# A change to a kernel

A Trainium2 kernel in raw Bass. Each change is traced through the code before it is run; then its result is given, and at the end why.

## The inputs

From the reference program:

~~~python
D_MODEL = 1024
BATCH = 1
SEQ = 512
DEPTH = 2
DEC_BATCH = 8
DEC_SEQ = 8
PAST_LEN = 256
PAGE_SIZE = 128
EPS = 1e-6
DN_HEADS = 4
DN_HEAD_DIM = 128
DN_WIDTH = DN_HEADS * DN_HEAD_DIM
CONV_WIDTH = 4
DN_CHUNK = 64
SWA_GROUPS = ((128, 1), (512, 4), (2048, 16))
N_SWA_GROUPS = len(SWA_GROUPS)
SWA_HEADS = 4
SWA_HEAD_DIM = 64
SWA_WIDTH = N_SWA_GROUPS * SWA_HEADS * SWA_HEAD_DIM
SWA_OUT = SWA_HEADS * SWA_HEAD_DIM
SWA_BLOCK = 128
ROPE_THETA = 10000.0
POOL_WINDOWS = (2, 4, 8, 16)
N_POOL_GROUPS = len(POOL_WINDOWS)
POOL_GROUP = 384
POOL_WIDTH = N_POOL_GROUPS * POOL_GROUP
POOL_BUF = max(POOL_WINDOWS) - 1
N_BRANCH = 3
IN_SIZES = (3 * DN_WIDTH, DN_WIDTH, DN_HEADS, DN_HEADS, 3 * SWA_WIDTH, POOL_WIDTH, N_BRANCH * D_MODEL)
IN_COLS = sum(IN_SIZES)
PEER_KEYS = 128
PEER_EXPERTS = PEER_KEYS * PEER_KEYS
PEER_HEADS = 8
PEER_TOPK = 16
PEER_DKEY = 256
PEER_BLOCK = 128
kernel_name = "hybrid_deltanet_dilated_pool_peer_step"
~~~

The reference program's inputs, by name, type and shape:

~~~text
x_prompt: float32 [1, 512, 1024]
x_sample: float32 [8, 8, 1024]
state_delta: float32 [2, 8, 4, 128, 128]
state_conv: float32 [2, 8, 3, 1536]
cache_win0: float32 [2, 8, 128, 2, 4, 64]
cache_win1: float32 [2, 8, 256, 2, 4, 64]
cache_win2: float32 [2, 8, 256, 2, 4, 64]
state_pool: float32 [2, 8, 15, 1536]
norm_mix: float32 [2, 1024]
w_in: float32 [2, 1024, 8968]
conv_w: float32 [2, 4, 1536]
a_log: float32 [2, 4]
dt_bias: float32 [2, 4]
dn_norm: float32 [2, 128]
w_pool: float32 [2, 4, 384, 384]
pool_scale: float32 [2, 1536]
w_branch: float32 [2, 2304, 1024]
w_out: float32 [2, 1024, 1024]
norm_ffn: float32 [2, 1024]
peer_query: float32 [2, 1024, 2048]
peer_subkeys: float32 [2, 2, 128, 128]
peer_up: float32 [2, 16384, 1024]
peer_down: float32 [2, 16384, 1024]
norm_final: float32 [1024]
~~~

## The kernel

This version passes the check below. Parts that the changes do not touch are left out, as marked.

~~~python
import itertools
import math
import numpy as np
from contextlib import ExitStack
import concourse.bass as bass
from concourse import mybir
F32 = mybir.dt.float32
U32 = mybir.dt.uint32
ALU = mybir.AluOpType
ACT = mybir.ActivationFunctionType
AX = mybir.AxisListType
D = 1024
DEPTH = 2
SEQ, NB, NT = 512, 8, 8
PAST = 256
EPS = 1e-6
H, HD = 4, 128
# ... lines 18 to 20 left out
SLOTS, SD = 4, 64
# ... lines 22 to 30 left out
KEYS, PH, TOPK = 128, 8, 16
EXPERTS = KEYS * KEYS
NQ = PH * 2
P = 128
TILES = 5
KT = D // P
NS = NB * NT
TOK = SEQ + NS
HALF = TOK // 2
ROWS = [P, P, P, P, NS]
# ... lines 41 to 47 left out
_at = 0
# ... lines 49 to 75 left out
    for _, dil in GROUPS[1:]:
# ... lines 77 to 81 left out
    for _, dil in GROUPS[1:]:
        seg.append((PAST + t - np.arange(PAST)[None]) % dil == 0)
    k = np.arange(32)[None]
    for _, dil in GROUPS:
# ... lines 86 to 97 left out
    first = 32 * (token % 32 // NT) + token % NT
# ... lines 99 to 132 left out
        self.summed = make("summed")
# ... lines 134 to 145 left out
        self.added = experts("added")
# ... lines 147 to 154 left out
        self.x_half = experts("x_half")
        self.square_half = experts("square_half")
        self.y_stored = experts("y_stored")
        self.downs_done = experts("downs_done")
        self.gelus = experts("gelus")
        self.weighted = experts("weighted")
        self.diagonal = experts("diagonal")
        self.x_copied = experts("x_copied")
# ... lines 163 to 214 left out
AT_MIX, AT_LATE, AT_WORK = 0, 8192, 16384
# ... lines 216 to 218 left out
        self.nc, self.at, self.end = nc, at, end
    def __call__(self, name, shape, dt=F32):
        at = self.at
# ... lines 222 to 238 left out
def table(g, name, rows=P):
    o, n = CONST[name]
    return g.consts[0:rows, o:o + n]
def ident(g, rows=P):
    return table(g, "ident", rows)[:, 0:rows]
def layer(ap, l):
    names = " ".join(f"d{i}" for i in range(len(ap.shape) - 1))
    first = names.split(" ")[0]
# ... lines 247 to 251 left out
    for first, last in g.runs[1 - g.turn]:
        pool.sem_clear(range(first, last + 1))
def clear_single(pool, runs):
    for first, last in runs:
# ... lines 256 to 259 left out
    sb = places.inner.above()
    rows = sb("rows", [P, TILES, D])
    gam, junk, ss = sb("gam", [P, D]), sb("junk", [P, D]), sb("ss", [P, 8])
# ... lines 263 to 342 left out
        last = nc.tensor.matmul(part_b(g, u), weights(k), rhs(k)[:, HALF:TOK], start=k == 0, stop=k == nk - 1)
# ... lines 344 to 352 left out
def load_slabs(sp, g, ring, sources, ahead=0):
# ... lines 354 to 372 left out
        sb = g.space(AT_LATE)
# ... lines 374 to 377 left out
        self.ring = self.inner("ring", [P, 2, 4096])
# ... lines 379 to 430 left out
                        last = nc.tensor.matmul(g.ps[0:ROWS[n], 6, n * 8:n * 8 + 8], parts[:, cols(n)], table(g, "fold"), start=True, stop=True)
# ... lines 432 to 540 left out
def delta_chunks(nc, g, t, o, l, zT, cc, vecs, ab, heads, gb, sb, slab):
# ... lines 542 to 553 left out
    row = lambda a, n: a[0:ROWS[n], n, :].rearrange("p (h d) -> p h d", h=H)
    bank = lambda b, r, w: g.ps[0:r, b, 0:H * w].rearrange("p (h c) -> p h c", h=H)
# ... lines 556 to 574 left out
    with nc.Block() as block:
# ... lines 576 to 607 left out
            def update(n, j):
                r = ROWS[n]
                if j == 0:
                    pe.wait_ge(s.masked, made((n, j)))
                else:
                    pe.wait_ge(s.act_a, mixed((n, j)))
                    pe.wait_ge(s.started, n + 1)
                    if j > 1:
                        pe.wait_ge(s.dve_a, mixed((n, j - 1)))
                if j < LEVELS - 1:
                    if before((n, j), firsts):
                        pe.wait_ge(s.inv_done, before((n, j), firsts))
                    for h in range(H):
                        if j == 0:
                            last = nc.tensor.matmul(g.ps[0:r, inv_bank((n, j)), h * r:(h + 1) * r], heads_of(lowm, n)[:, h], ident(g, r),
                                                    start=True, stop=True)
                        else:
                            last = nc.tensor.matmul(g.ps[0:r, inv_bank((n, j)), h * r:(h + 1) * r], heads_of(invT, n)[:, h],
                                                    heads_of(mid, n)[:, h], start=True, stop=True)
                    last.then_inc(s.inv_sum, 1)
                if j > 0:
                    if before((n, j), mids):
                        pe.wait_ge(s.dve_a, before((n, j), mids))
                    for h in range(H):
                        last = nc.tensor.matmul(g.ps[0:r, invT_bank((n, j)), h * r:(h + 1) * r], heads_of(mid, n)[:, h],
                                                heads_of(invT, n)[:, h], start=True, stop=True)
                    last.then_inc(s.pe_b, 1)
# ... lines 635 to 685 left out
        def _(dve):
# ... lines 687 to 711 left out
            def products(n):
# ... lines 713 to 723 left out
                else:
                    ins = nc.vector.tensor_copy(lastg[:, 16:48].rearrange("p (h b) -> p h b", h=H),
# ... lines 726 to 728 left out
            def update(n, j):
                r = ROWS[n]
                if j < LEVELS - 1:
                    dve.wait_ge(s.inv_sum, first_part((n, j)))
                    if j > 0:
                        dve.wait_ge(s.inv_done, first_part((n, j - 1)))
                    nc.vector.tensor_tensor(heads_of(inv, n), bc(ident(g, r), 1, H) if j == 0 else heads_of(inv, n),
                                            bank(inv_bank((n, j)), r, r), ALU.subtract).then_inc(s.inv_done, 1)
                if j > 0:
                    dve.wait_ge(s.pe_b, mixed((n, j)))
                    nc.vector.tensor_tensor(heads_of(invT, n), heads_of(invT, n), bank(invT_bank((n, j)), r, r), ALU.subtract
                                            ).then_inc(s.dve_a, 1)
# ... lines 741 to 791 left out
    sq, rn, junk = kbg[:, 2, 0:H * NS], kbg[:, 3, 0:H * NS], kbg[:, 3, H * NS:H * NS + HD]
# ... lines 793 to 797 left out
    with nc.Block() as block:
# ... lines 799 to 809 left out
        def _(pe):
# ... lines 811 to 884 left out
            def sample_states(u):
                h, half = u // 2, u % 2
                own = slice(32 * half, 32 * half + 32)
# ... lines 888 to 932 left out
        def _(pool):
            clear_other_set(pool, g)
            def spread(half):
                own = slice(32 * half, 32 * half + 32)
# ... lines 937 to 994 left out
        def _(dve):
# ... lines 996 to 1002 left out
            def next_state(n):
# ... lines 1004 to 1006 left out
                to = state[:, (n + 1) % 2]
# ... lines 1008 to 1031 left out
            def sample_state(u):
                h, half = u // 2, u % 2
                part = st[:, h, 4 * half:4 * half + 4]
# ... lines 1035 to 1081 left out
        self.layer, self.halves, self.before, self.units = layer_of, halves, before, units
        self.per = len(halves)
# ... lines 1084 to 1092 left out
class Gates:
    def __init__(self, nc, g, t, run, ring, out, l, weights_in, stored):
        self.nc, self.g, self.number, self.run = nc, g, l, GATE_RUNS[run]
# ... lines 1096 to 1103 left out
        self.ring, self.out, self.weights_in, self.stored = ring, out, weights_in, stored
# ... lines 1105 to 1115 left out
    def project(self, pe, v, bank=7, behind=0, hT=None):
# ... lines 1117 to 1134 left out
    def copy(self, act, v, bank=7):
        g, s = self.g, self.g.s
        i, c = v // self.run.per, self.run.halves[v % self.run.per]
        if v % self.run.per == 0 and (self.number or i >= GATE_OUT):
            act.wait_ge(self.stored[i % GATE_OUT], 16 * (self.number * (self.run.units // GATE_OUT) + i // GATE_OUT))
        act.wait_ge(s.gate_sum, self.run.before + v + 1)
        at = c.start - self.columns.start
        self.nc.scalar.copy(self.out[:, i % GATE_OUT, at:at + c.stop - c.start], g.ps[:, bank, 0:c.stop - c.start]).then_inc(s.gate_copied, 1)
# ... lines 1143 to 1148 left out
    late, sb = g.space(AT_LATE), g.space(AT_WORK)
# ... lines 1150 to 1166 left out
def store_rows(eng, o, l, kv, rows, done):
    heads2 = lambda ap: ap.rearrange("b t v h d -> b t v (h d)")
    count = 0
    for i in range(3):
        for n in range(3 if i == 0 else 0, 4):
            at = n * P if i else 0
# ... lines 1173 to 1180 left out
    ring = (slab, sb("ring", [P, KT, WB]))
    qk = sb("qk", [P, TILES, 2 * SW])
    tmp = sb("tmp", [P, 2, 4 * 24 * 32])
    half = lambda n, i: qk[0:ROWS[n], n, :].rearrange("p (h a d) -> p h a d", h=24, a=2)[:, :, i]
# ... lines 1185 to 1295 left out
def window_prompt(nc, g, o, l, vals, vals_s, qkT, gates, caches, sb):
# ... lines 1297 to 1302 left out
    def segments(n):
        out, at = [], 0
# ... lines 1305 to 1312 left out
    place = lambda a, i: (4, a * 256) if i == 0 else (2 * a + i - 1, 0)
    events = []
    for u, (n, _) in enumerate(units):
# ... lines 1316 to 1325 left out
    with nc.Block() as block:
# ... lines 1327 to 1339 left out
        def _(pe):
            def scores(v):
                n, h0 = units[2 * v]
                if v:
                    pe.wait_ge(s.dve_a, 2 * v)
                seg = segments(n)[0]
                for a, k in ((0, 0), (1, 1), (0, 1), (1, 2), (0, 2), (1, 0)):
                    i, m0, m = seg[k][0:3]
                    bank, at = place(a, i)
                    if (a, k) == (1, 0):
                        pe.wait_ge(s.pe_d, v + 1)
                    last = nc.tensor.matmul(g.ps[:, bank, at:at + m * P], qT(n, i, h0 + a), kTt(m0, m0 + m, i, h0 + a), start=True, stop=True)
                    if (a, k) == (0, 0):
                        last.then_inc(s.pe_d, 1)
                last.then_inc(s.pe_a, 1)
# ... lines 1355 to 1377 left out
            def values(v):
# ... lines 1379 to 1382 left out
                for j, (i, m) in enumerate(tiles):
                    for a in range(2):
                        at = i * 256 + (h0 + a) * SD
# ... lines 1386 to 1392 left out
        def _(act):
            quad = 0
            def exps(u):
# ... lines 1396 to 1398 left out
                nc.scalar.activation(sc[:, u % 2, 0:w], sc[:, u % 2, 0:w], ACT.Exp, bias=stat[:, u % 2, 1:2], scale=SD ** -0.5,
                                     accum_out=stat[:, u % 2, 2:3]).then_inc(s.act_a, 1)
# ... lines 1401 to 1423 left out
        def _(dve):
            link = Link(dve, s.link_dve)
            def first(u):
# ... lines 1427 to 1455 left out
QUAD = 4
S_CACHED, S_OWN = 5 * P, QUAD * NT
# ... lines 1458 to 1477 left out
def window_samples(nc, g, t, l, vals_s, qkT_s, gates, caches, turned, low, high, slots):
# ... lines 1479 to 1483 left out
    sums = low("sums", [P, 2, P])
# ... lines 1485 to 1489 left out
    with nc.Block() as block:
# ... lines 1491 to 1502 left out
        def _(pe):
# ... lines 1504 to 1506 left out
            def scores(u):
                half, pair = S_UNITS[u]
                bank = score_bank(u)
                if u == 0:
                    pe.wait_ge(s.copied, 2)
                if u == 2:
                    pe.wait_ge(s.map0, 16)
                if u >= 2:
                    pe.wait_ge(s.act_c, u - 1)
                    pe.wait_ge(s.dve_c, u - 1)
                    pe.wait_ge(s.act_d, u - 1)
                for j, (i, m) in enumerate(CACHE_TILES):
                    for c in range(QUAD):
                        to = g.ps[32 * c:32 * c + 32, bank + j // 4, (j % 4) * P:(j % 4 + 1) * P]
                        nc.tensor.matmul(to, apart[:, 2 * i + pair, half * QUAD + c].rearrange("p a t -> p (a t)"),
                                         caches.keys[half][:, c, 2 * j + pair, :], start=True, stop=True)
                for i in range(3):
                    for c in range(QUAD):
                        to = g.ps[32 * c:32 * c + 32, bank + 1, P + i * S_OWN:P + (i + 1) * S_OWN]
                        last = nc.tensor.matmul(to, apart[:, 2 * i + pair, half * QUAD + c].rearrange("p a t -> p (a t)"),
                                                qkT_s[:, 6 + 2 * i + pair, half * S_OWN:(half + 1) * S_OWN], start=True, stop=True)
                last.then_inc(s.pe_b, 1)
            def turn(u):
                half = S_UNITS[u][0]
                bank, own = score_bank(u), slice(half * S_OWN, (half + 1) * S_OWN)
# ... lines 1532 to 1538 left out
            def values(u):
                half, pair = S_UNITS[u]
                own = slice(half * S_OWN, (half + 1) * S_OWN)
# ... lines 1542 to 1587 left out
        def _(act):
# ... lines 1589 to 1591 left out
            def exps(u):
                act.wait_ge(s.dve_e, u + 1)
                nc.scalar.activation(sc[u % 2][:], sc[u % 2][:], ACT.Exp, bias=stat[:, u % 2, 1:2], scale=SD ** -0.5,
                                     accum_out=stat[:, u % 2, 2:3]).then_inc(s.act_b, 1)
# ... lines 1596 to 1600 left out
            def copy_sums(u):
# ... lines 1602 to 1604 left out
                nc.scalar.copy(sums[:, u % 2, :], g.ps[:, score_bank(u), 0:P]).then_inc(s.act_d, 1)
# ... lines 1606 to 1628 left out
        def _(dve):
            link = Link(dve, s.link_dve)
            def first(u):
# ... lines 1632 to 1635 left out
                nc.vector.tensor_tensor(sc[u % 2][:, 0:512], g.ps[:, bank, :], mask[:, 0:512], ALU.add).then_inc(s.dve_b, 1)
# ... lines 1637 to 1645 left out
            def turned(u):
                half, bank = S_UNITS[u][0], score_bank(u) + 1
                own = slice(half * S_OWN, (half + 1) * S_OWN)
# ... lines 1649 to 1653 left out
                nc.vector.tensor_copy(pT[own, u % 2, 5:8], g.ps[own, bank, P:4 * P].rearrange("p (k c) -> p k c", k=3)).then_inc(s.dve_c, 1)
                dve.wait_ge(s.link_dve, link.n)
            def out(u):
                half, pair = S_UNITS[u]
                at = SEQ + half * S_OWN
                dve.wait_ge(s.pe_c, u + 1)
                for a in range(2):
                    rows = slice(a * SD, (a + 1) * SD)
                    ins = nc.vector.tensor_copy(g.ob[rows, pair, at:at + S_OWN].rearrange("p (c t) -> p c t", c=QUAD),
                                                g.ps[rows, 2, 0:P].rearrange("p (c x) -> p c x", c=QUAD)[:, :, a * NT:(a + 1) * NT])
                    if a == 0:
                        ins.then_inc(s.link_dve, 1)
                        link.n += 1
                dve.wait_ge(s.link_dve, link.n)
                ins.then_inc(s.out_done, 1)
# ... lines 1669 to 1691 left out
UW = UP + NB * US
# ... lines 1693 to 1695 left out
POOL_SLABS = POOL_UNITS // 4
SLOT = 4096
def pool_weights(t, l, i):
    first = 4 * (POOL_SLABS - 1 - i)
# ... lines 1700 to 1702 left out
def pool_stage(nc, g, t, o, l, oc, slots, merge, gates):
    s = g.s
    sb, high = g.space(AT_WORK), g.space(AT_OC + PW // P * TOK)
    wp, ext = sb("wp", [P, 2, 3, PG]), sb("ext", [P, 2, 3, UW])
    sums, spare = sb("sums", [P, 2, UW]), sb("spare", [P, 2, UW])
# ... lines 1708 to 1719 left out
    with nc.Block() as block:
# ... lines 1721 to 1758 left out
        def _(pe):
# ... lines 1760 to 1771 left out
            def raw(p):
# ... lines 1773 to 1788 left out
                if p % 4 == 3:
                    pe.wait_ge(s.pe_a, p + 1)
                    pe.sem_inc(s.slab_free, 1)
# ... lines 1792 to 1799 left out
        def _(act):
            def raw(p):
# ... lines 1802 to 1811 left out
                nc.scalar.copy(ext[:, k % 2, c, PBUF:PBUF + HALF], bank_a(p)).then_inc(s.act_a, 1)
            def scale(k):
# ... lines 1814 to 1898 left out
class Output:
# ... lines 1900 to 1904 left out
        sb = g.space(AT_WORK)
        self.merged, self.w_out, self.term = sb("merged", [P, KT, TOK]), sb("w_out", [P, KT, D]), sb("term", [P, TOK])
        mix = g.space(AT_MIX)
        self.gam, self.junk, self.ss = mix("gam", [P, D]), mix("junk", [P, D]), mix("ss", [P, 8])
        self.columns = [(j, b) for j in range(KT) for b in range(3)]
        self.units = len(self.columns)
    def place(self, n):
        return self.ORDER.index(n)
    def added(self, n):
        return 2 * (self.place(n) + 1)
    def bank(self, n, i):
        return 7 if n == 4 else 4 + 2 * (n % 2) + i
    def sync(self, sp):
# ... lines 1918 to 1925 left out
        sp.dma_start(self.gam[:], self.gamma.broadcast_to([P, D])).then_inc(s.loaded2, 16)
# ... lines 1927 to 1978 left out
    def scalar(self, act, first_queries, first_scores):
# ... lines 1980 to 1983 left out
        for v, n in enumerate(self.ORDER):
# ... lines 1985 to 1992 left out
            nc.scalar.activation(self.junk[0:r], g.x[0:r, n, :], ACT.Square, accum_out=self.ss[0:r, n:n + 1]).then_inc(s.squared, 1)
# ... lines 1994 to 1997 left out
    def vector(self, dve, link, first_route):
        nc, g, s = self.nc, self.g, self.g.s
        for u, (j, b) in enumerate(self.columns):
            dve.wait_ge(s.gate_open, j + 1)
            dve.wait_ge(s.branch_sum, u + 1)
            to, gt = (self.merged[:, j, :] if b == 0 else self.term[:]), self.merge.gate(j)[:, b]
            nc.vector.tensor_tensor(to[:, 0:HALF], gt[:, 0:HALF], g.ps[:, u % 2, 0:HALF], ALU.mult).then_inc(s.link_dve, 1)
            link.n += 1
            nc.vector.tensor_tensor(to[:, HALF:TOK], gt[:, HALF:TOK], g.ps[:, 2 + u % 2, 0:HALF], ALU.mult).then_inc(s.branch_read, 1)
# ... lines 2007 to 2009 left out
            if b == 2:
                dve.sem_inc(s.merged_done, 1)
        for v, n in enumerate(self.ORDER):
# ... lines 2013 to 2017 left out
            for i in range(2):
                part = g.x[0:r, n, i * 512:(i + 1) * 512]
                dve.wait_ge(s.out_sum, 2 * v + (2 if n == 4 else i + 1))
                at = i * NS if n == 4 else 0
                nc.vector.tensor_tensor(part, part, g.ps[at:at + r, self.bank(n, i), :], ALU.add).then_inc(s.x_added, 1)
# ... lines 2023 to 2031 left out
class Late:
    def __init__(self, room):
        self.places = room[:, 0:LATE * 2 * D].rearrange("p (i d) -> p i d", i=LATE)
        parts, at = [], 0
# ... lines 2036 to 2041 left out
        self.hT, self.ring, self.keysT = parts
class Router:
    def __init__(self, nc, g, sb, sc, sc0, ids, gates):
        self.nc, self.g, self.sc, self.sc0, self.ids, self.gates = nc, g, sc, sc0, ids, gates
        self.top, self.at = sb("top", [P, 2, TOPK]), sb("at", [P, 2, TOPK], U32)
# ... lines 2047 to 2059 left out
    def part(self, dve, link, n, h, k):
# ... lines 2061 to 2076 left out
        else:
# ... lines 2078 to 2083 left out
            link(v.tensor_tensor(self.pick[0:r], self.pick[0:r], bc(self.atf[0:r], 2, TOPK), ALU.mult))
            link(v.reduce_sum(self.num[0:r], self.pick[0:r], AX.X))
            link(v.scalar_tensor_tensor(out=self.num[0:r, 0], in0=self.num[0:r, 0], scalar=float(KEYS), in1=self.num[0:r, 1],
                                        op0=ALU.mult, op1=ALU.add))
            v.tensor_scalar(self.ids[self.chosen(n, h)], self.num[0:r, 0], g.before[0:r], None, ALU.add).then_inc(g.s.routed, 1)
    def gate_exp(self, act, n, h):
# ... lines 2090 to 2094 left out
        self.nc.scalar.activation(gt, gt, ACT.Exp, accum_out=self.den[0:r, i % 2, 0:1]).then_inc(s.gate_exp, 1)
# ... lines 2096 to 2100 left out
        v.tensor_scalar(gt, gt, self.den[0:r, i % 2, 1:2], None, ALU.mult).then_inc(s.gate_ready, 1)
GROUP = 2
DIAGS = 8
CHOICES = PH * TOPK
# ... lines 2105 to 2122 stand in the diff
EARLY, MIXED, LATE = 8, 2, 2
# ... lines 2124 to 2136 stand in the diff
    if q < BEGUN:
        return BEGIN[q % len(BEGIN)]
    if q < EXTENDED:
        return FEW[(q - BEGUN) % len(FEW)]
    return GO_ON[(q - EXTENDED) % len(GO_ON)]
PLACE = [place_of(q) for q in range(PAIRS)]
USES = [PLACE.count(i) for i in range(PLACES)]
# ... lines 2144 to 2151 stand in the diff
def squares_at(i):
    return [n for tiles, start in BATCHES for n in tiles if i == start + n - tiles[0]]
def means_at(i):
    return [tiles for tiles, start in BATCHES if i == start + len(tiles) + 1]
def roots_at(i):
    return [tiles for tiles, start in BATCHES if i == start + len(tiles) + 2]
def rows_at(i):
    return [n for tiles, start in BATCHES for n in tiles if i == start + len(tiles) + 4 + 2 * (n - tiles[0])]
def turns_at(i):
# ... lines 2161 to 2173 stand in the diff
        self.gamma = t["norm_mix"][bass.ds(l + 1, 1)] if hT is not None else t["norm_final"]
        sb = g.space(AT_MIX + KT * TOK)
        self.gam, self.junk, self.ss, self.spare = sb("gam", [P, D]), sb("junk", [P, D]), sb("ss", [P, 8]), sb("spare", [P, 8])
        if hT is not None:
            late = g.space(AT_LATE + LATE * 2 * D)
            self.ahead = Gates(nc, g, t, RUN_AHEAD, late("gate_ring", [P, GATE_RING, KT, P]), late("gate_out", [P, GATE_OUT, AHEAD]), 0,
                               g.s.ahead_weights, g.s.ahead_stored)
    def sync(self, sp):
        s, g = self.g.s, self.g
        if self.hT is not None:
            sp.wait_ge(s.pe_b, NQ)
            sp.wait_ge(s.far_sums, NQ)
            for i in range(GATE_RING):
                self.ahead.load(sp, i)
        sp.dma_start(self.gam[:], self.gamma.broadcast_to([P, D])).then_inc(s.next_gamma, 16)
        if self.hT is None:
            for n in range(LAST_TILE):
                sp.wait_ge(s.next_rows, n + 1)
                sp.dma_start(self.o["y_p"][0, n * P:(n + 1) * P], self.rows[:, n]).then_inc(s.y_stored, 16)
            for a in range(2):
                sp.wait_ge(s.next_rows, LAST_TILE + a + 1)
                sp.dma_start(self.o["y_s"].rearrange("b t d -> (b t) d")[:, a * 512:(a + 1) * 512],
                             self.rows[0:NS, LAST_TILE, a * 512:(a + 1) * 512]).then_inc(s.y_stored, 16)
            sp.wait_ge(s.y_stored, 16 * (LAST_TILE + 2))
        else:
            for i in range(AHEAD_UNITS):
# ... lines 2200 to 2207 stand in the diff
        nc, g, s = self.nc, self.g, self.g.s
        for n in squares_at(i):
            if n == 0:
# ... lines 2211 to 2217 stand in the diff
            batch = self.ss[:, tiles[0]:tiles[-1] + 1]
            nc.scalar.activation(batch, batch, ACT.Sqrt).then_inc(s.next_rooted, 1)
        if self.hT is not None:
            for n in turns_at(i):
                act.wait_ge(s.next_turned, n + 1)
                self.copy_half(nc.scalar.copy, n, 0)
            for v in gates_at(i):
                self.ahead.copy(act, v, 6 + v % 2)
    def copy_half(self, copy, n, half):
        g, r = self.g, ROWS[n]
        copy(self.hT[:, 4 * half:4 * half + 4, cols(n)],
             g.ps[:, 4 + half, :].rearrange("p (k c) -> p k c", k=4)[:, :, 0:r]).then_inc((g.s.next_hT_a, g.s.next_hT_b)[half], 1)
    def scale(self, n, columns):
# ... lines 2231 to 2256 left out
    def tensor(self, pe, i):
# ... lines 2258 to 2267 left out
        for v in gates_at(i):
            if v == 0:
                pe.wait_ge(s.scored0, NQ)
                pe.wait_ge(s.scored, NQ)
                pe.wait_ge(s.far_scored, 2 * NQ)
                pe.wait_ge(s.next_hT_a, len(BATCHES[0][0]))
                pe.wait_ge(s.next_hT_b, len(BATCHES[0][0]))
            self.ahead.project(pe, v, 6 + v % 2, 1 if v else 0, self.hT)
    def last_scalar(self, act):
        nc, g, s = self.nc, self.g, self.g.s
# ... lines 2278 to 2306 stand in the diff
        link(nc.vector.tensor_scalar(root, root, 1.0 / D, EPS, ALU.mult, ALU.add))
        nc.vector.reciprocal(root, root).then_inc(s.next_mean, 1)
        dve.wait_ge(s.next_rooted, len(BATCHES) + 1)
        dve.wait_ge(s.x_half, 2)
        for a in range(2):
            self.scale(LAST_TILE, slice(a * 512, (a + 1) * 512))
        if self.hT is not None:
            dve.wait_ge(s.next_turned, LAST_TILE + 2)
            self.copy_half(nc.vector.tensor_copy, LAST_TILE, 1)
    def last_tensor(self, pe):
        s = self.g.s
        if self.hT is not None:
            pe.wait_ge(s.next_hT_a, LAST_TILE)
            pe.wait_ge(s.next_hT_b, LAST_TILE)
            for a in range(2):
                pe.wait_ge(s.next_rows, LAST_TILE + a + 1)
                self.turn(pe, LAST_TILE, a).then_inc(s.next_turned, 1)
def score_expert_stage(nc, g, t, l, rows, sc, sc0, ids, gates, router, late, w_q, out, sb, following):
    s = g.s
    table_rows = t["peer"].rearrange("l e d -> (l e) d")
# ... lines 2327 to 2335 stand in the diff
            return early[:, i]
# ... lines 2337 to 2357 stand in the diff
            out.sync(sp)
            sp.wait_ge(s.branch_sum, out.units)
            sp.wait_ge(s.branch_read, out.units)
            sp.dma_start(late.keysT[:], layer(t["subkeys_t"], l)).then_inc(s.loaded, 16)
            for u in range(NQ):
# ... lines 2363 to 2367 left out
            sp.wait_ge(s.gate_ready, len(HEADS))
            sp.wait_ge(s.routed, len(HEADS))
# ... lines 2370 to 2373 left out
        def _(pool):
            clear_other_set(pool, g)
            for i, (n, c0) in enumerate(BY_GROUP):
                if n == TILES - 1 and c0 == 0:
                    pool.wait_ge(s.doubled, 48)
                elif n < TILES - 1 and c0 % TOPK == 0:
                    pool.wait_ge(s.routed, ROUTES.index((n, c0 // TOPK)) + 1)
                for k in range(GROUP):
                    q, c = i * GROUP + k, c0 + k
                    if q == FREE_FIRST:
                        pool.wait_ge(s.out_sum, 2 * TILES)
# ... lines 2385 to 2394 stand in the diff
        def _(dve):
            link = Link(dve, s.link_dve)
            opened = []
            def route(n, h, k):
                if k == 0 and (n, h) != (0, 0):
                    router.normalise(dve, link, *opened[-1])
                router.part(dve, link, n, h, k)
                if k == 3:
                    opened.append((n, h))
# ... lines 2404 to 2423 stand in the diff
                    dve.wait_ge(s.doubled, 48)
                for k in range(GROUP):
                    q = i * GROUP + k
                    up = place(q)[:, 0:D]
# ... lines 2428 to 2435 stand in the diff
                        router.normalise(dve, link, *ROUTES[-1])
# ... lines 2437 to 2443 stand in the diff
            link(nc.vector.tensor_scalar(g.before[:], g.before[:], float(EXPERTS), None, ALU.add))
        @block.scalar
        def _(act):
            def query(u, a):
                i, c = halves.index((u, a)), columns(u, a)
                act.wait_ge(s.pe_a, i + 1)
                if u >= 2:
                    act.wait_ge(s.far_sums if a else s.pe_b, u - 1)
                nc.scalar.copy(qT[:, u % 2, c], g.ps[:, 4 + i % 2, 0:c.stop - c.start]).then_inc(s.act_a, 1)
            def first_queries():
                for u in range(2):
                    act.wait_ge(s.pe_e, u + 1)
                    nc.scalar.copy(qT[:, u, cols(0)], g.ps[:, 2 + u, 0:P]).then_inc(s.act_e, 1)
            def first_scores():
                for u in range(2):
                    act.wait_ge(s.pe_d, u + 1)
                    nc.scalar.copy(sc0[:, 0, u, :], g.ps[:, 2 + u, 0:P]).then_inc(s.scored0, 1)
            def scores(u, a):
                if a:
                    act.wait_ge(s.far_sums, u + 1)
                    nc.scalar.copy(sc[:, u, 1:3, :], g.ps[:, 7, 0:2 * P].rearrange("p (n k) -> p n k", n=2)).then_inc(s.far_scored, 1)
                    nc.scalar.copy(sc[0:NS, u, 3, :], g.ps[0:NS, 7, 2 * P:3 * P]).then_inc(s.far_scored, 1)
                    return
                act.wait_ge(s.pe_b, u + 1)
                if u >= 2:
                    if u >= 4:
# ... lines 2470 to 2486 stand in the diff
                    act.wait_ge(s.weighted, i - 1)
                nc.scalar.activation(gel[:, i % 2], dot[:, i % 2], ACT.Gelu).then_inc(s.gelus, 1)
                if i in slots and slots[i][2] == 3:
                    router.gate_exp(act, *slots[i][0:2])
# ... lines 2491 to 2511 stand in the diff
        def _(pe):
            def query(u, a):
                i, c = halves.index((u, a)), columns(u, a)
                if a == 0:
                    pe.wait_ge(unit_ring[u % Q_RING], 16 * (u // Q_RING + 1))
                if i >= 2:
                    pe.wait_ge(s.act_a, i - 1)
                for k in range(KT):
                    last = nc.tensor.matmul(g.ps[:, 4 + i % 2, 0:c.stop - c.start], late.ring[:, u % Q_RING, k, :],
                                            late.hT[:, k, c], start=k == 0, stop=k == KT - 1)
                last.then_inc(s.pe_a, 1)
            def first_queries():
                pe.wait_ge(s.hT_a, out.place(0) + 1)
                pe.wait_ge(s.hT_b, out.place(0) + 1)
# ... lines 2526 to 2535 left out
            def scores(u, a):
                pe.wait_ge(s.act_a, asked(u, a))
                if a == 0:
                    if u:
                        pe.wait_ge(s.scored, u)
# ... lines 2541 to 2603 stand in the diff
    with ExitStack() as ctx:
        g = State()
        sb = lambda name, shape, dt=F32: ctx.enter_context(nc.sbuf_tensor(fresh(name), shape, dt))
        numbers = []
        def common():
            made, numbers = {}, []
            def once(name):
                if name not in made:
                    made[name] = ctx.enter_context(nc.semaphore(name))
                    numbers.append(made[name].num)
                return made[name]
            return once, numbers
        def runs_of(numbers):
            numbers, runs = sorted(numbers), []
            first = numbers[0]
            for a, b in zip(numbers, numbers[1:] + [None]):
                if b != a + 1:
                    runs.append((first, a))
                    first = b
            return runs
        (keep, _), (mixing, of_mixing), (experts, of_experts) = common(), common(), common()
        def one_set(suffix):
            numbers = []
            def make(name):
                sem = ctx.enter_context(nc.semaphore(name + suffix))
                numbers.append(sem.num)
# ... lines 2630 to 2638 left out
        g.before = sb("before", [P, 1])
        floor, top = nc.sbuf_base, nc.sbuf_top
        floor = -(-floor // 32) * 32
        g.space = lambda at: Room(nc, floor + 4 * at, top)
        g.ps = ctx.enter_context(nc.psum_tensor("ps", [P, 8, 512], F32))
# ... lines 2644 to 2733 left out
~~~

## The check

Each version is built for the chip and then run in the instruction-level simulator with its race detector on. The run must end, and the outputs must be finite and agree with the reference within bounds. A version can fail by a data race, a semaphore race, a deadlock, NaN or inf, wrong values, a read of memory that it has not written, or a refusal by the build. The simulator fills memory that was never written with NaN and refuses most reads of bytes that still belong to an earlier tile. The race detector takes semaphore waits and drains, with what follows from them, as order. Queue order serves between TensorE's matmuls and transposes, except in the row-tile case below; on another engine it does not order a compute instruction's write after an earlier compute instruction's read, whatever the distance. It also counts as data races, when nothing orders them, two engines on one PSUM bank and 32-partition quadrant, reads included; two matmuls from different row tiles of one tiling mode into one bank and quadrant; and two Pool instructions in which different Q7 cores both read or both write the same 16 partitions, the cores being counted from each operand's start partition. A wait on an engine's compute instruction covers its earlier compute instructions. Most reads of SBUF or PSUM bytes last written under another tensor's name are refused, padding included.

## Change 1, to the kernel above

~~~diff
--- before.py
+++ after.py
@@ -2105,18 +2105,14 @@
 COUNT = [CHOICES * ROWS[n] // P for n in range(TILES)]
 PAIRS = sum(COUNT)
 STEP = TOPK // GROUP
-TOGETHER = 2
-HEADS = [(n, h) for h in range(PH) for n in range(TOGETHER)] + [(n, h) for n in range(TOGETHER, TILES) for h in range(PH)]
-BY_GROUP = [(n, h * TOPK + c) for n, h in HEADS[:(TILES - 1) * PH] for c in range(0, TOPK, GROUP)]
-BY_GROUP += [(TILES - 1, c) for c in range(0, COUNT[TILES - 1], GROUP)]
+HEADS = [(n, h) for n in range(TILES) for h in range(PH)]
+BY_GROUP = [(n, c) for n in range(TILES) for c in range(0, COUNT[n], GROUP)]
 ROUTE_AT = {}
 for _h in range(PH):
-    _start = _h * TOGETHER * STEP
-    _parts = {0: (1, _h), 8: (0, _h + 1), 12: (TOGETHER, _h)} if _h < PH - 1 else {0: (1, _h), 8: (TOGETHER, _h)}
-    for _at, _head in _parts.items():
-        ROUTE_AT.update({_start + _at + k: _head + (k,) for k in range(4)})
-for _i, _head in enumerate(itertools.product(range(TOGETHER + 1, TILES), range(PH), range(4))):
-    ROUTE_AT[TOGETHER * PH * STEP + _i] = _head
+    for _at, _head in ({0: (0, _h + 1), 4: (1, _h)} if _h < PH - 1 else {0: (1, _h)}).items():
+        ROUTE_AT.update({_h * STEP + _at + k: _head + (k,) for k in range(4)})
+for _i, _head in enumerate(itertools.product(range(2, TILES), range(PH), range(4))):
+    ROUTE_AT[PH * STEP + _i] = _head
 ROUTES = [(0, 0)] + [ROUTE_AT[i][0:2] for i in sorted(ROUTE_AT) if ROUTE_AT[i][2] == 0]
 assert sorted(ROUTES) == sorted(HEADS)
 TILE_END = [max(i for i, (m, c) in enumerate(BY_GROUP) if m == n) for n in range(TILES)]
@@ -2124,13 +2120,20 @@
 LATE_WORDS = 4 * 2 * D
 PLACES = EARLY + MIXED + LATE
 AT_MIXED = AT_MIX + 4096
-EXTENDED = 244
+EXTENDED = 114
 Q_RING = 3
 NEAR = 2 * P
-ASKED = ((0, 2), (3, 4), (6, 9), (11, 13))
-FIRST_ASKED, REST_ASKED = ((3, 5), (5, 6), (8, 10), (12, 13)), (0, 2)
+FIRST_ASKED = (("query", 0, 0), ("query", 1, 0), ("scores", 0, 0), ("scores", 1, 0), ("query", 0, 1), ("query", 2, 0), ("scores", 0, 1),
+               ("query", 1, 1), ("query", 3, 0), ("scores", 1, 1), ("scores", 2, 0), ("scores", 3, 0))
+REST_ASKED = {0: (("query", 2, 1),), 1: (("scores", 2, 1), ("query", 3, 1)), 2: (("scores", 3, 1),)}
+ASKED = {0: ("query", 0, 0), 1: ("query", 1, 0), 2: ("scores", 0, 0), 3: ("scores", 1, 0),
+         4: ("query", 0, 1), 5: ("query", 1, 1), 6: ("scores", 0, 1), 7: ("scores", 1, 1)}
+def asked_at(i):
+    step, at = divmod(i, STEP)
+    kind, v, a = ASKED[at]
+    return REST_ASKED.get(i, ()) + (((kind, 2 * (step + 2) + v, a),) if step + 2 < PH else ())
 FREE_FIRST = 3
-BEGIN, BEGUN = (8, 9, 7, 0, 1, 2, 3, 4, 5, 6), 90
+BEGIN, BEGUN = (8, 9, 7, 0, 1, 2, 3, 4, 5, 6), 32
 FEW = (7, 0, 1, 2, 3, 4, 5, 6)
 GO_ON = (10, 11, 1, 2, 3, 4, 0, 5, 6, 7)
 def place_of(q):
@@ -2144,8 +2147,8 @@
 LAST = [max([k for k in range(q) if PLACE[k] == PLACE[q]], default=-1) for q in range(PAIRS)]
 TURN = [PLACE[:q].count(PLACE[q]) for q in range(PAIRS)]
 LAST_TILE = TILES - 1
-ROUTES_DONE = max(max(ROUTE_AT), TILE_END[TOGETHER] + 5)
-BATCHES = ((0, 1, 2), ROUTES_DONE + 3), ((3,), TILE_END[TILES - 2] + 5)
+ROUTES_DONE = max(max(ROUTE_AT), TILE_END[2] + 2)
+BATCHES = ((0, 1, 2), ROUTES_DONE + 1), ((3,), TILE_END[TILES - 2] + 5)
 GATES_AT = BATCHES[0][1] + 15
 def batch_of(n):
     return next(i for i, (tiles, _) in enumerate(BATCHES) if n in tiles)
@@ -2161,13 +2164,7 @@
     return rows_at(i - 2)
 def gates_at(i):
     return [v for v in range(GATE_RUNS[RUN_AHEAD].total) if GATES_AT + 4 * v // 3 == i]
-BY_VECTOR = [q for q in range(2 * GATES_AT, PAIRS - 6) if q % 2 == 1]
-BY_TENSOR = [q for q in range(PAIRS) if q not in BY_VECTOR]
-SUMMED = list(itertools.accumulate(0 if q in BY_VECTOR else 1 for q in range(PAIRS)))
-TILE_OF = [n for n, c0 in BY_GROUP for k in range(GROUP)]
-FIRST_SUM = min(q for q in BY_TENSOR if TILE_OF[q] == LAST_TILE - 1)
-FIRST_OWN = min(q for q in BY_VECTOR if TILE_OF[q] == LAST_TILE)
-added_by = lambda q: len([k for k in BY_VECTOR if k <= q])
+ORDER_OF_TILES = ((0, 0), (1, 1), (0, 1), (1, 0))
 class NextNorm:
     def __init__(self, nc, g, t, l, o, rows, hT, places):
         self.nc, self.g, self.t, self.l, self.o, self.rows, self.hT, self.places = nc, g, t, l, o, rows, hT, places
@@ -2200,8 +2197,7 @@
                 self.ahead.store(sp, i)
             self.ahead.stored_all(sp)
             for i in range(2):
-                sp.wait_ge(s.added, len(BY_VECTOR))
-                sp.wait_ge(s.downs_done, SUMMED[PAIRS - 5 + 2 * i])
+                sp.wait_ge(s.downs_done, len(BY_GROUP) - 2 + i)
                 to, src = self.places.first_slab(i)
                 sp.dma_start(to, src).then_inc(s.in_slab[i], 16)
     def scalar(self, act, i):
@@ -2211,7 +2207,7 @@
                 act.wait_ge(s.routed, len(HEADS))
             else:
                 act.wait_ge(s.next_squared, n)
-            act.wait_ge(s.x_copied, n + 1)
+            act.wait_ge(s.x_copied, 2 * (n + 1))
             nc.scalar.activation(self.junk[:], g.x[:, n, :], ACT.Square, accum_out=self.ss[:, n:n + 1]).then_inc(s.next_squared, 1)
         for tiles in roots_at(i):
             act.wait_ge(s.next_mean, batch_of(tiles[0]) + 1)
@@ -2278,29 +2274,26 @@
         act.wait_ge(s.next_squared, LAST_TILE)
         act.wait_ge(s.next_rooted, len(BATCHES))
         nc.scalar.activation(self.spare[:, 2:3], self.ss[:, 0:1], ACT.Sqrt).then_inc(s.square_half, 1)
-        act.wait_ge(s.summed, TILES)
         act.wait_ge(s.square_half, 1)
         for a in range(2):
+            act.wait_ge(s.x_half, a + 1)
             if a:
-                act.wait_ge(s.x_half, 1)
                 act.wait_ge(s.square_half, 2)
-            nc.scalar.activation(self.junk[0:NS, 0:512], g.ps[0:NS, self.bank(a), :], ACT.Square, accum_out=self.spare[0:NS, a:a + 1]
-                                 ).then_inc(s.square_half, 1)
+            nc.scalar.activation(self.junk[0:NS, 0:512], g.x[0:NS, LAST_TILE, a * 512:(a + 1) * 512], ACT.Square,
+                                 accum_out=self.spare[0:NS, a:a + 1]).then_inc(s.square_half, 1)
         act.wait_ge(s.next_mean, len(BATCHES) + 1)
         root = self.ss[0:NS, LAST_TILE:TILES]
         nc.scalar.activation(root, root, ACT.Sqrt).then_inc(s.next_rooted, 1)
         if self.hT is not None:
             act.wait_ge(s.next_turned, LAST_TILE + 1)
             self.copy_half(nc.scalar.copy, LAST_TILE, 0)
-    def bank(self, a):
-        return 2 * (LAST_TILE % 2) + a
     def last_vector(self, dve, link):
         nc, g, s = self.nc, self.g, self.g.s
-        dve.wait_ge(s.summed, TILES)
-        for a in (1, 0):
-            if a == 0:
-                dve.wait_ge(s.square_half, 2)
-            nc.vector.tensor_copy(g.x[0:NS, LAST_TILE, a * 512:(a + 1) * 512], g.ps[0:NS, self.bank(a), :]).then_inc(s.x_half, 1)
+        dve.wait_ge(s.downs_done, len(BY_GROUP))
+        for a in range(2):
+            to = g.x[0:NS, LAST_TILE, a * 512:(a + 1) * 512]
+            link(nc.vector.tensor_tensor(to, to, g.ps[0:NS, a, :], ALU.add))
+            nc.vector.tensor_tensor(to, to, g.ps[NS:P, a, :], ALU.add).then_inc(s.x_half, 1)
         dve.wait_ge(s.square_half, 3)
         root = self.ss[0:NS, LAST_TILE:TILES]
         link(nc.vector.tensor_tensor(root, self.spare[0:NS, 0:1], self.spare[0:NS, 1:2], ALU.add))
@@ -2327,9 +2320,8 @@
     landed = lambda q: 16 * (l * USES[PLACE[q]] + TURN[q] + 1)
     early, qT = g.space(AT_WORK)("early", [P, EARLY, 2 * D]), sb("qT", [P, 2, TOK])
     dot, gel, weight = (sb(name, [P, 2, GROUP]) for name in ("dot", "gel", "weight"))
-    diag = sb("diag", [P, DIAGS, P])
+    diag = sb("diag", [P, DIAGS, NS])
     mixed = g.space(AT_MIXED)("mixed", [P, MIXED, 2 * D])
-    own = g.space(AT_MIX + KT * TOK + 2 * D + 16)("own", [P, D])
     def place(q):
         i = PLACE[q]
         if i < EARLY:
@@ -2337,21 +2329,11 @@
         return mixed[:, i - EARLY] if i < EARLY + MIXED else late.places[:, i - EARLY - MIXED]
     unit_ring = (s.slab0, s.slab1, s.map0)
     slots = ROUTE_AT
-    halves = [(u + v, a) for u in range(0, NQ, 2) for a in range(2) for v in range(2)]
+    asking = [asked_at(i) for i in range(len(BY_GROUP))]
+    halves = [(u, a) for part in [FIRST_ASKED] + asking for kind, u, a in part if kind == "query"]
     columns = lambda u, a: slice(NEAR, TOK) if a else slice(P if u < 2 else 0, NEAR)
     asked = lambda u, a: halves.index((u, a)) + 1
-    asking = [[] for _ in BY_GROUP]
-    for step in range(PH - 1):
-        i, u = step * TOGETHER * STEP, 2 * (step + 1)
-        at = FIRST_ASKED if step == 0 else ASKED
-        for a in range(2):
-            for v in range(2):
-                asking[i + at[2 * a][v]].append(("query", u + v, a))
-                asking[i + at[2 * a + 1][v]].append(("scores", u + v, a))
-        if step == 0:
-            for v in range(2):
-                asking[REST_ASKED[v]].insert(0, ("query", v, 1))
-                asking[REST_ASKED[v] + 2].insert(0, ("scores", v, 1))
+    tile_group = lambda n: min(i for i, (m, c) in enumerate(BY_GROUP) if m == n)
     with nc.Block() as block:
         @block.sync
         def _(sp):
@@ -2385,10 +2367,8 @@
                     if q == EXTENDED:
                         pool.wait_ge(s.pe_b, NQ)
                         pool.wait_ge(s.far_sums, NQ)
-                    if LAST[q] in BY_VECTOR:
-                        pool.wait_ge(s.added, added_by(LAST[q]))
-                    elif LAST[q] >= 0:
-                        pool.wait_ge(s.downs_done, SUMMED[LAST[q]])
+                    if LAST[q] >= 0:
+                        pool.wait_ge(s.downs_done, LAST[q] // GROUP + 1)
                     pool.indirect_dma_start(place(q), None, table_rows,
                                             bass.IndirectOffsetOnAxis(ap=ids[:, n, c:c + 1], axis=0)).then_inc(s.pair[PLACE[q]], 16)
         @block.vector
@@ -2404,20 +2384,13 @@
             def first_route():
                 for k in range(4):
                     route(0, 0, k)
-            def add_own(i):
-                for q in range(i * GROUP, (i + 1) * GROUP):
-                    if q in BY_VECTOR:
-                        n, k, row = TILE_OF[q], q % GROUP, place(q)[:, D:2 * D]
-                        w = weight[:, i % 2, k:k + 1]
-                        dve.wait_ge(s.weighted, i + 1)
-                        if added_by(q) > 1:
-                            dve.wait_ge(s.added, added_by(q) - 1)
-                        if q == FIRST_OWN:
-                            last = nc.vector.tensor_scalar(own[:], row, w, None, ALU.mult)
-                        else:
-                            to = own[:] if n == LAST_TILE else g.x[:, n, :]
-                            last = nc.vector.scalar_tensor_tensor(out=to, in0=row, scalar=w, in1=to, op0=ALU.mult, op1=ALU.add)
-                        last.then_inc(s.added, 1)
+            def fold(n):
+                dve.wait_ge(s.downs_done, TILE_END[n] + 1)
+                for r in range(2):
+                    rows_of_half = slice(r * NS, (r + 1) * NS)
+                    to = g.x[rows_of_half, n, :].rearrange("p (a c) -> p a c", a=2)
+                    link(nc.vector.tensor_tensor(to, to, g.ps[0:NS, 2 * r:2 * r + 2, :], ALU.add))
+                    nc.vector.tensor_tensor(to, to, g.ps[NS:P, 2 * r:2 * r + 2, :], ALU.add).then_inc(s.x_copied, 1)
             out.vector(dve, link, first_route)
             for i, (n, c0) in enumerate(BY_GROUP):
                 if (n, c0) == (TILES - 1, 0):
@@ -2428,8 +2401,8 @@
                     dve.wait_ge(s.pair[PLACE[q]], landed(q))
                     nc.vector.scalar_tensor_tensor(out=up, in0=up, scalar=1.0, in1=rows[:, n, :], op0=ALU.mult,
                                                    op1=ALU.mult, accum_out=dot[:, i % 2, k:k + 1]).then_inc(s.dots_done, 1)
-                if i:
-                    add_own(i - 1)
+                if c0 == 0 and n:
+                    fold(n - 1)
                 if i in slots:
                     route(*slots[i])
                     if slots[i] == ROUTES[-1] + (3,):
@@ -2437,7 +2410,7 @@
                 dve.wait_ge(s.gelus, i + 1)
                 dve.wait_ge(s.gate_ready, ROUTES.index((n, c0 // TOPK)) + 1 if n < TILES - 1 else len(HEADS))
                 if i >= 2:
-                    dve.wait_ge(s.diagonal, SUMMED[(i - 1) * GROUP - 1])
+                    dve.wait_ge(s.diagonal, (i - 1) * GROUP)
                 nc.vector.tensor_tensor(weight[:, i % 2], gel[:, i % 2], gates[:, n, c0:c0 + GROUP], ALU.mult).then_inc(s.weighted, 1)
                 following.vector(dve, link, i)
             following.last_vector(dve, link)
@@ -2470,17 +2443,20 @@
                         act.wait_ge(s.routed, ROUTES.index((0, u // 2 - 2)) + 1)
                     nc.scalar.copy(sc0[:, u // 2 % 2, u % 2, :], g.ps[:, 6, 0:P]).then_inc(s.scored0, 1)
                 nc.scalar.copy(sc[:, u, 0, :], g.ps[:, 6, P:2 * P]).then_inc(s.scored, 1)
-            def copy_x(n):
-                act.wait_ge(s.summed, n + 1)
-                r = ROWS[n]
-                nc.scalar.copy(g.x[0:r, n, :].rearrange("p (a c) -> p a c", a=2), g.ps[0:r, 2 * (n % 2):2 * (n % 2) + 2, :]).then_inc(s.x_copied, 1)
+            def ask(kind, u, a):
+                if kind == "query":
+                    query(u, a)
+                else:
+                    scores(u, a)
             out.scalar(act, first_queries, first_scores)
-            query(0, 0)
-            query(1, 0)
+            for kind, u, a in FIRST_ASKED[:2]:
+                ask(kind, u, a)
             out.turned(act, nc.scalar.copy, 3, 0)
-            scores(0, 0)
-            scores(1, 0)
+            for kind, u, a in FIRST_ASKED[2:4]:
+                ask(kind, u, a)
             router.gate_exp(act, 0, 0)
+            for kind, u, a in FIRST_ASKED[4:]:
+                ask(kind, u, a)
             for i, (n, c0) in enumerate(BY_GROUP):
                 act.wait_ge(s.dots_done, (i + 1) * GROUP)
                 if i >= 2:
@@ -2491,21 +2467,12 @@
                 act.wait_ge(s.weighted, i + 1)
                 for k in range(GROUP):
                     q = i * GROUP + k
-                    if q in BY_VECTOR:
-                        continue
-                    d = SUMMED[q] - 1
-                    if d >= DIAGS:
-                        act.wait_ge(s.downs_done, d - DIAGS + 1)
-                    nc.scalar.activation(diag[:, d % DIAGS, 0:ROWS[n]], table(g, "ident" if ROWS[n] == P else "ident2"), ACT.Copy,
-                                         scale=weight[:, i % 2, k:k + 1]).then_inc(s.diagonal, 1)
+                    if q >= DIAGS:
+                        act.wait_ge(s.downs_done, (q - DIAGS) // GROUP + 1)
+                    nc.scalar.activation(diag[:, q % DIAGS, :], table(g, "ident2"), ACT.Copy, scale=weight[:, i % 2, k:k + 1]
+                                         ).then_inc(s.diagonal, 1)
                 for kind, u, a in asking[i]:
-                    if kind == "query":
-                        query(u, a)
-                    else:
-                        scores(u, a)
-                for done in range(TILES - 1):
-                    if i == TILE_END[done] + 4:
-                        copy_x(done)
+                    ask(kind, u, a)
                 following.scalar(act, i)
             following.last_scalar(act)
         @block.tensor
@@ -2541,63 +2508,52 @@
                     pe.wait_ge(s.scored0, max(u, 2))
                 elif u:
                     pe.wait_ge(s.far_scored, 2 * u)
-                for n in range(TOGETHER, TILES) if a else range(1 if u < 2 else 0, TOGETHER):
-                    at = (n - TOGETHER * a) * P
+                for n in range(2, TILES) if a else range(1 if u < 2 else 0, 2):
+                    at = (n - 2 * a) * P
                     last = nc.tensor.matmul(g.ps[0:ROWS[n], 6 + a, at:at + P], qT[:, u % 2, cols(n)],
                                             late.keysT[:, u % 2, :], start=True, stop=True)
                 last.then_inc(s.far_sums if a else s.pe_b, 1)
-            def add_x(n, first):
-                r = ROWS[n]
-                for m in range(2):
-                    last = nc.tensor.matmul(g.ps[0:r, 2 * (n % 2) + m, :], ident(g, r), g.x[0:r, n, m * 512:(m + 1) * 512],
-                                            start=first, stop=not first)
+            def ask(kind, u, a):
+                if kind == "query":
+                    query(u, a)
+                else:
+                    scores(u, a)
+            def sums(i, n, m):
+                for r, k in ORDER_OF_TILES:
+                    q, half = i * GROUP + k, slice(r * NS, (r + 1) * NS)
+                    last = nc.tensor.matmul(g.ps[k * NS:(k + 1) * NS, 2 * r + m, :], diag[half, q % DIAGS, :],
+                                            place(q)[half, D + m * 512:D + (m + 1) * 512], start=i == tile_group(n), stop=i == TILE_END[n])
+                return last
+            def sample_sums(i, n, m):
+                for k in range(GROUP):
+                    q = i * GROUP + k
+                    last = nc.tensor.matmul(g.ps[k * NS:(k + 1) * NS, m, :], diag[:, q % DIAGS, :],
+                                            place(q)[:, D + m * 512:D + (m + 1) * 512], start=i == tile_group(n), stop=i == TILE_END[n])
                 return last
             out.tensor(pe, first_queries, first_scores)
             pe.wait_ge(s.x_added, out.added(2))
             pe.wait_ge(s.hT_a, out.place(1) + 1)
             pe.wait_ge(s.hT_b, out.place(1) + 1)
-            query(0, 0)
-            query(1, 0)
+            for kind, u, a in FIRST_ASKED[:2]:
+                ask(kind, u, a)
             out.turn(pe, 3)
             pe.wait_ge(s.x_added, out.added(3))
-            scores(0, 0)
-            scores(1, 0)
+            for kind, u, a in FIRST_ASKED[2:4]:
+                ask(kind, u, a)
             pe.wait_ge(s.hT_a, TILES)
             pe.wait_ge(s.hT_b, TILES)
+            for kind, u, a in FIRST_ASKED[4:]:
+                ask(kind, u, a)
             for i, (n, c0) in enumerate(BY_GROUP):
-                r = ROWS[n]
-                if c0 == 0 and n >= 2:
-                    pe.wait_ge(s.x_copied, n - 1)
-                if c0 == 0 and n != LAST_TILE - 1:
-                    add_x(n, True)
+                if c0 == 0 and n:
+                    pe.wait_ge(s.x_copied, 2 * n)
                 for kind, u, a in asking[i]:
-                    if kind == "query":
-                        query(u, a)
-                    else:
-                        scores(u, a)
+                    ask(kind, u, a)
                 following.tensor(pe, i)
-                for k in range(GROUP):
-                    q = i * GROUP + k
-                    if q in BY_VECTOR:
-                        continue
-                    pe.wait_ge(s.diagonal, SUMMED[q])
-                    for m in range(2):
-                        ins = nc.tensor.matmul(g.ps[0:r, 2 * (n % 2) + m, :], diag[:, (SUMMED[q] - 1) % DIAGS, 0:r],
-                                               place(q)[:, D + m * 512:D + (m + 1) * 512], start=q == FIRST_SUM,
-                                               stop=n < LAST_TILE - 1 and c0 + k == COUNT[n] - 1)
-                    ins.then_inc(s.downs_done, 1)
-                if i == TILE_END[n] and n < LAST_TILE - 1:
-                    pe.wait_ge(s.downs_done, SUMMED[(i + 1) * GROUP - 1])
-                    pe.sem_inc(s.summed, 1)
-                if i == TILE_END[LAST_TILE - 1] + 1:
-                    pe.wait_ge(s.added, added_by(TILE_END[LAST_TILE - 1] * GROUP + 1))
-                    add_x(LAST_TILE - 1, False).then_inc(s.summed, 1)
-                if i == TILE_END[LAST_TILE]:
-                    pe.wait_ge(s.added, len(BY_VECTOR))
-                    for m in range(2):
-                        last = nc.tensor.matmul(g.ps[0:r, 2 * (n % 2) + m, :], table(g, "ident2"), own[:, m * 512:(m + 1) * 512],
-                                                start=False, stop=True)
-                    last.then_inc(s.summed, 1)
+                pe.wait_ge(s.diagonal, (i + 1) * GROUP)
+                for m in range(2):
+                    last = sums(i, n, m) if n < LAST_TILE else sample_sums(i, n, m)
+                last.then_inc(s.downs_done, 1)
             following.last_tensor(pe)
     next_semaphores(g)
 def build(nc, t, o):
~~~

### Trace

1. Hunks in diff order.
 - HEADS, BY_GROUP, ROUTE_AT: tiles now run in order, 64 groups each for tiles 0 to 3 and 32 for tile 4, so 288 groups.
 - EXTENDED 244 to 114, BEGUN 90 to 32; FIRST_ASKED, REST_ASKED, ASKED get new values and `asked_at` is new.
 - ROUTES_DONE, BATCHES are new numbers; BY_VECTOR, SUMMED, `own` are gone.
 - NextNorm: slab waits count groups in `downs_done`, squares wait `x_copied` 2(n+1), and the last tile is added in SBUF from banks 0 and 1.
 - `diag` becomes [128, 8, 64]; `halves` follows the ask order.
 - Pool waits `LAST[q] // GROUP + 1`.
 - Vector: `fold` replaces `add_own`. Scalar: `copy_x` goes and diagonals use ident2. Tensor: `sums` and `sample_sums` replace the single accumulation and `add_x`.

2. Do the routes come before their uses? At h=0, (0,1) occupies groups 0..3 and (1,0) groups 4..7. At h=6, (0,7) is at 48..51 and (1,6) at 52..55; (1,7) is at 56..59; (2,0) starts at 64 and (4,7) ends at 159. Each route's k=0 normalises the previous one, so (0,h+1) is normalised at 8h+4, before group 8(h+1). (0,0) is normalised at group 0 before its `gate_ready` wait. (1,7) is normalised at 64 and used at 120. ROUTES has 40 distinct heads, as the assertion asks.

3. Ask order. `halves` starts (0,0),(1,0),(0,1),(2,0),(1,1),(3,0), then (2,1),(4,0) at group 0, (3,1),(5,0) at group 1, (4,1) at 4, (5,1) at 5. Scores with a=0 run u=0,1,2,3, then 4 and 5 at groups 2 and 3; a=1 runs 0,1, then 2 at group 1, 3 at group 2, 4 at 6, 5 at 7. Both counters rise in u order, so `pe_b` and `far_sums` keep their meaning.

4. Does qT get overwritten early? query(2,0) copies after `pe_b` >= 1, scores(0,0), issued earlier. query(2,1) needs `far_sums` >= 1, in FIRST_ASKED. query(4,1) needs 3, given at group 1; query(5,1) needs 4, given at group 2. No wait points forward.

5. Can Tensor and Scalar block each other in the asks? Tensor at asking[1] runs scores(2,1), needing `act_a` >= 7; Scalar makes that copy in asking[0], after group 0's diagonals, which need no later sum. query(5,0), index 9, needs `act_a` >= 8, from asking[0] too. Scalar's asks `FIRST_ASKED[4:]` before the loop follow gate_exp(0,0), which depends on Vector's first route, itself issued inside `out.vector`. For sc0, scores(4,0) waits for routed >= 1, already met. The weight ring's refill lines are left out; ring slot order needs (0,1) before (3,0) and (2,1) before (5,0), and both hold.

6. Bank first uses. query(0,1) takes bank 4 after `act_a` >= 1. scores(0,1) takes bank 7, which held tile 4's output sums; Tensor waits `hT_a` and `hT_b` for TILES first, and those tiles are made after Vector added the sums to x. Banks 2 and 3 are now written at group 0 instead of later. Scalar's `first_scores` reads them; scores(2,0) waits `scored0` >= 2 before the loop. Branch sums and turns there are consumed before the complete hT exists.

7. The new matmuls. For r, k: lhsT is diag[64r:64r+64, q%8, :], K=64, M=64; rhs has the same 64 partitions and 512 columns; output is ps[64k:64k+64, 2r+m]. Do different row tiles meet in one bank? Row half 0 writes banks 0 and 1, half 1 writes 2 and 3, so never, as the Trainium skill's PSUM page demands of row tiles. Output starts 0 and 64 are legal column positions, and 512 fp32 is one bank.

8. Accumulation flags. Each (r, k, m) region gets exactly one matmul per group. At group 0 all carry start. A start clears its bank over the written quadrants: k=0 clears quadrants 0 and 1, k=1 clears 2 and 3. No partial sum is lost. Same at groups 64, 128, 192; sample_sums does it at 256 in banks 0 and 1.

9. Values. ident2 served 64-row diagonals over 128 partitions before, so row p holds its one at column p%64; each half is a 64x64 diagonal. Bank 2r partitions 0..63 hold even q, 64..127 odd q, for tokens 64r onward. `fold` adds both to x[64r:64r+64]. x is no longer put through PSUM by `add_x`, and here it is the starting operand once. Tile 4 sums both halves by K=128, then adds ps[0:64] and ps[64:128]. The arithmetic agrees.

10. Are fold's operands legal? One input is SBUF, the other PSUM; only one PSUM tensor, shape [64,2,512] on all sides, starts at 0 or 64. The two-SBUF-input hazard does not arise. The second add reads the first's result: `link(...)` closes that with its semaphore. Earlier reads of g.x by Scalar and Vector need a wait, since queue order is not enough; `downs_done` >= 64 follows from matmuls that follow hT, made from rows computed from x.

11. Boundary, group 64. Vector: dots, then fold(0) waits `downs_done` 64. Tensor's group 63 needs diagonal 128, from weighted 64, issued in Vector's group 63. Scalar's q=127 waits (119)//2+1 = 60. Tensor's group 64 waits `x_copied` >= 2, two increments per fold. At 256 it waits 8, met by fold(3). No cycle, and no bank is read while Tensor writes it.

12. Ring buffers. diag q reuses q-8, guarded by (q-8)//2+1. Weight slot i%2 waits diagonal (i-1)*2, covering group i-2. The one increment per group is on the last matmul; does it cover the other row tile's reads? The Trainium skill's TensorE page says matmuls start and end in program order, so yes.

13. Places. q=32 gives place 7, last at 22; q=40 gives 7, last at 32. At 114 and 115 come places 10 and 11; 116 takes 1, last 106; 120 takes 0, last 113, group 56 against 60. The last ask is group 47, so `pe_b` and `far_sums` NQ arrive before q=114 is needed at group 57. `landed` is computed from the same tables, and each place has one gather in flight.

14. NextNorm. ROUTES_DONE = 193, squares at 194..196, rows at 201, 203, 205, turns at 203, 205, 207, gates from 209. Tile 3: squares 260, turn 267. Folds at 192 and 256 precede. Regions overlapping places 8 and 9 were last gathered before q=32.

15. End. q=572..575 sit in places 6, 7, 10, 11, the same phase as before. Slab waits 286 and 287 mean q through 571 and 573, equal to the earlier thresholds. Last tile: Vector waits 288, `x_half` rises per half, Scalar squares g.x half a after a+1, and junk's reuse waits `square_half` 2. Vector then waits 3. Counts meet.

16. Removed waits: `summed` and `added` have no printed reader left. `diag` shrinks and `own` goes, so space falls. Left-out lines might use a removed name; nothing printed shows it.

17. Nothing fails in the trace. The riskiest access is the row-tiled accumulation with its fold; `2 * r + m` keeps row tiles in separate banks and `pe.wait_ge(s.x_copied, 2 * n)` guards reuse. The forecast is a pass.

Verdict before the run: it passes the check (chance of passing: 82 in 100).

### Result

The version passed the check. It also gave the right result on a Trainium2 chip.

## Why change 1 passed

A near version failed with a data race:

~~~text
RaceCondition: Single-core race (core 0)
WRITE(ring_2_64) without proper synchronization with prior op WRITE(early_1_5908) that updates pair1 to 960, but this WRITE only waited on pair1 >= 944. Both are SDMA packets (numbered per (queue, engine) ring, over the whole run, in the order their producers registered them): prior is packets on SWDGE queue 0 (qPoolDynamic) engines 0,1,2,3,4,5,6,7,8,9,10,11,12,13,14,15 (#625 on engine 0); current is packets on HWDGE queue of SP (qSPDynamicHW) engines 0,1,2,3,4,5,6,7,8,9,10,11,12,13,14,15 (#221 on engine 0): different DMA queues, and nothing but a waited semaphore orders packets across queues. [cut]
[cut]
~~~

From that version to this one:

~~~diff
--- before.py
+++ after.py
@@ -2121,5 +2121,5 @@
 PLACES = EARLY + MIXED + LATE
 AT_MIXED = AT_MIX + 4096
-EXTENDED = 112
+EXTENDED = 114
 Q_RING = 3
 NEAR = 2 * P
@@ -2134,5 +2134,5 @@
     return REST_ASKED.get(i, ()) + (((kind, 2 * (step + 2) + v, a),) if step + 2 < PH else ())
 FREE_FIRST = 3
-BEGIN, BEGUN = (8, 9, 7, 0, 1, 2, 3, 4, 5, 6), 30
+BEGIN, BEGUN = (8, 9, 7, 0, 1, 2, 3, 4, 5, 6), 32
 FEW = (7, 0, 1, 2, 3, 4, 5, 6)
 GO_ON = (10, 11, 1, 2, 3, 4, 0, 5, 6, 7)
~~~

The easiest place to break is the end of a layer. SP refills slabs for the next projection over places that the experts' gathers may still be writing. Its only printed guard is `sp.wait_ge(s.downs_done, len(BY_GROUP) - 2 + i)`, that is 286 and 287, which covers q through 571 and 573. Any place gathered at q=574 or 575 must therefore lie outside the slabs.

With `EXTENDED = 114`, (575-114)%10 = 1, so q=574 and 575 take places 10 and 11, in the late region. Place 1 was last taken at q=566, group 283, inside both waits.

In the near version, `EXTENDED = 112` and `BEGUN` 30 put q=574 in place 1 and q=575 in place 2. Place 1 then has 3+10+47 = 60 gathers, exactly the message's `pair1` 960. The waits reach only its 59th (q=564), exactly 944. So the slab write `ring_2` met the gather into `early_1`. Which slab it was is not printed. The rule is the message's: nothing but a waited semaphore orders packets across queues. The Trainium skill's DMA page agrees.

The sums hold too: `2 * r + m` gives each row tile its own banks, and `pe.wait_ge(s.x_copied, 2 * n)` holds them until folded.

The trace in hindsight. The forecast was right. Step 15 decided it: places 6, 7, 10, 11 for q=572 to 575, and waits covering q through 571 and 573, both recounted and correct. It is the phase that the near version lost. The step did not name which places the slabs cover, since `first_slab` is not printed, so it rested on the match with the older kernel. Steps 7 and 8, on banks and start flags, also hold. The result settles the doubts of steps 5 and 6 on the weight ring's refill and the earlier use of banks 2, 3 and 7, and that of step 16 on removed names in left-out lines; all three rested partly on lines left out.

To carry over. When a change moves the phase of a rotating buffer schedule, recompute which places the last uses take, and compare them with the counts that the next stage's refill waits for.
